# A change to a kernel

A Trainium2 kernel in Tile. Each change is traced through the code before it is run; then its result is given, and at the end why.

## The inputs

From the reference program:

~~~python
D_MODEL = 2048
BATCH = 1
SEQ = 256
DEPTH = 2
HEAD_DIM = 128
N_HEADS = D_MODEL // HEAD_DIM
A_Q_HEADS = N_HEADS // 2
A_KV_HEADS = A_Q_HEADS // 4
A_HALF_WINDOW = 128
B_HEADS = N_HEADS - A_Q_HEADS
B_CONFIGS = ((128, 1), (512, 4), (2048, 16))
C_HEADS = N_HEADS
GRID_W = 64
NA_KH = 8
NA_KW = 16
RMS_EPS = 1e-5
NEG = -1e30
A_Q_COLS = A_Q_HEADS * HEAD_DIM
A_KV_COLS = A_KV_HEADS * HEAD_DIM
B_COLS = B_HEADS * HEAD_DIM
AB_WIDTH = A_Q_COLS + B_COLS
AB_SPLITS = (A_Q_COLS,
             A_Q_COLS + A_KV_COLS,
             A_Q_COLS + 2 * A_KV_COLS,
             A_Q_COLS + 2 * A_KV_COLS + B_COLS,
             A_Q_COLS + 2 * A_KV_COLS + 2 * B_COLS,
             A_Q_COLS + 2 * A_KV_COLS + 3 * B_COLS)
AB_IN_COLS = A_Q_COLS + 2 * A_KV_COLS + 3 * B_COLS + AB_WIDTH
C_WIDTH = C_HEADS * HEAD_DIM
C_IN_COLS = 4 * C_WIDTH
DEPTH_2 = 1
POOL_WINDOWS = (2, 4, 8, 16)
POOL_GROUPS = 4
POOL_GROUP_DIM = D_MODEL // 16
GDN_HEAD_DIM = 128
GDN_CONV = 4
def setup_inputs(seed=0):
    out = dict(first_inputs(seed))
    for name, value in second_inputs(seed + 1).items():
        if name != "x":
            out[name + "_2"] = value
    return out
def setup_inputs(seed=0):
    import zlib
    import numpy as np
    out = dict(_drawn_inputs(seed))
    spreads = {}
    factors = {'ln_ab': 7.675,
     'sink_a': 4.877,
     'ln_c': 8.0,
     'rpb_c': 4.262,
     'norm1_w_2': 3.823,
     'pool_b_2': 64.0,
     'gdn_norm_w_2': 23.605,
     'lru_conv_b_2': 10.573,
     'lru_ba_2': 200.0,
     'lru_bx_2': 198.16,
     'norm2_w_2': 12.386,
     'final_norm_w_2': 22.687,
     'pool_scale_2': 7.782}
    for name, (base, spread) in spreads.items():
        noise = np.random.default_rng([zlib.crc32(name.encode()), seed]).standard_normal(out[name].shape)
        drawn = base * np.exp(spread * noise) if base else spread * noise
        out[name] = __import__('jax').numpy.asarray(drawn.astype(out[name].dtype))
    for name, factor in factors.items():
        out[name] = (out[name] * factor).astype(out[name].dtype)
    return out
~~~

## The kernel

This version passes the check below.

~~~python
from collections import deque
from contextlib import ExitStack
import numpy as np
import concourse.bass as bass
from concourse import mybir
F32 = mybir.dt.float32
F32R = mybir.dt.float32r
AF = mybir.ActivationFunctionType
ALU = mybir.AluOpType
AX = mybir.AxisListType.X
D = 2048
T = 256
P = 128
KT = D // P
HD = 128
NEG = -1e30
QK_SCALE = HD ** -0.5
GDN_H = 6
LRU_B = 6
POOL_G = 4
FF = 3 * D
FT = FF // P
PCOL = {}
_n = 0
for _name, _w in (("ln_ab", 16), ("ln_c", 16), ("ln_f", 16), ("norm1", 16), ("norm2", 16), ("fin", 16),
                  ("gconv", 72), ("lconv", 24), ("lconv_b", 6), ("lba", 6), ("lbx", 6), ("llam", 6),
                  ("pb", 4), ("psc", 4), ("fconv", 144), ("gnorm", 1)):
    PCOL[_name] = _n
    _n += _w
NP = _n
RCOL = {"sink": 0, "alog": 8, "dtb": 14}
NR = 20
CCOL = {}
_n = 0
for _name, _w in (("ident", 128), ("incl", 128), ("after", 128), ("m1", 128), ("m2", 128), ("m4", 128),
                  ("m8", 128), ("m16", 128), ("m32", 128), ("ones", 1), ("cmask", 64), ("cnt", 64)):
    CCOL[_name] = _n
    _n += _w
NCONST = _n
LEVELS = (1, 2, 4, 8, 16, 32)
ORDER_2 = [(0, 0), (1, 0), (0, 1), (1, 1), (0, 2), (3, 0), (0, 3), (3, 1), (0, 4), (3, 2), (0, 5), (1, 2), (2, 0),
           (1, 3), (2, 1), (3, 3), (2, 2), (3, 4), (2, 3), (3, 5), (1, 4), (1, 5)]
def tile_kernel(tc, a, out, upto="out"):
    nc = tc.nc
    V, S, G, PE = nc.vector, nc.scalar, nc.gpsimd, nc.tensor
    with ExitStack() as ctx:
        pool = ctx.enter_context(tc.tile_pool(name="sb", bufs=1))
        psum = ctx.enter_context(tc.tile_pool(name="ps", bufs=1, space=bass.MemoryType.PSUM))
        ctx.enter_context(tc.manual_schedule())
        counter = [0]
        NT, ND, NG = 30, 7, 14
        def sb(shape, tag, bufs=1, dtype=F32):
            counter[0] += 1
            return pool.tile(shape, dtype, tag=tag, name=f"{tag}_{counter[0]}", bufs=bufs)
        def tmp(*shape):
            t = sb([P, T], "t", NT)
            if not shape:
                return t
            return t.rearrange("p (a b) -> p a b", a=shape[0])
        phase = ctx.enter_context(ExitStack())
        att_pool = phase.enter_context(tc.tile_pool(name="att", bufs=1))
        late = {}
        def wide():
            counter[0] += 1
            return att_pool.tile([P, 2 * T + 8], F32, tag="d", name=f"d_{counter[0]}", bufs=ND)
        def gtile():
            if not late:
                phase.close()
                late["pool"] = ctx.enter_context(tc.tile_pool(name="late", bufs=1))
            counter[0] += 1
            return late["pool"].tile([P, T], F32, tag="g", name=f"g_{counter[0]}", bufs=NG)
        def ps(tag, bufs):
            counter[0] += 1
            return psum.tile([P, 2 * T], F32, tag=tag, name=f"{tag}_{counter[0]}", bufs=bufs)
        NRAW, NWHL, AHEAD, LOAD = 3, 10, 2, 4
        NQ, KQ = 4, KT // 4
        const = sb([P, NCONST], "const")
        par = sb([P, NP], "par")
        rows = sb([P, NR], "rows")
        neghalf = sb([P, 16], "neghalf")
        V.memset(neghalf, -0.5)
        S.activation(sb([P, 1], "first"), neghalf[:, :1], AF.Copy)
        def cst(name, w=P):
            return const[:, CCOL[name]:CCOL[name] + w]
        ident = cst("ident")
        ones = cst("ones", 1)
        def col(name, i=0):
            c = PCOL[name] + i
            return par[:, c:c + 1]
        def cols_of(name, n):
            return par[:, PCOL[name]:PCOL[name] + n]
        units = []
        hooks = {}
        def unit(w, hl, evac, kind="F", quick=False):
            units.append({"i": len(units), "w": w, "hl": hl, "evac": evac, "kind": kind, "quick": quick,
                          "whl": [None] * NQ})
        def at_load(f, after=0):
            hooks.setdefault(len(units) + after, []).append(f)
        def load_quarter(u, q):
            if q == 0:
                u["raw"] = sb([P, KT, P], "raw", NRAW)
            s = slice(KQ * q, KQ * (q + 1))
            nc.sync.dma_start(u["raw"][:, s, :], u["w"][:, s, :])
        def load_unit(u):
            if u["kind"] == "S":
                raw = sb([P, KT, 12], "raw12")
                nc.sync.dma_start(raw, u["w"])
            else:
                raw = sb([P, KT, P], "raw", NRAW)
                for j in range(2):
                    s = slice(j * KT // 2, (j + 1) * KT // 2)
                    nc.sync.dma_start(raw[:, s, :], u["w"][:, s, :])
            u["raw"] = raw
            for f in hooks.pop(u["i"], []):
                f()
        def split_unit(u, q):
            n = 12 if u["kind"] == "S" else P
            if u["kind"] == "S":
                w = sb([P, KQ, 2, 12], "whl12", NQ, F32R)
            else:
                w = sb([P, KQ, 2, P], "whl", NWHL, F32R)
            r = u["raw"][:, KQ * q:KQ * (q + 1), :]
            S.activation(w[:, :, 0, :], r, AF.Copy)
            V.tensor_sub(w[:, :, 1, :], r, w[:, :, 0, :].bitcast(F32))
            u["whl"][q] = w
        def mm_unit(u, q):
            if q == 0:
                u["acc"] = ps("s" if u["i"] < 2 else "t", 2) if u["i"] < 4 else ps("acc", 3)
            acc, w, hl = u["acc"], u["whl"][q], u["hl"]
            for j in range(KQ):
                k = KQ * q + j
                if u["kind"] == "F":
                    PE.matmul(acc, lhsT=w[:, j, 0, :], rhs=hl[k], start=(k == 0), stop=False)
                    PE.matmul(acc[:, T:], lhsT=w[:, j, 1, :], rhs=hl[k][:, :T], start=False, stop=(k == KT - 1))
                elif u["kind"] == "G":
                    o = acc[:, :T]
                    PE.matmul(o, lhsT=w[:, j, 0, :], rhs=hl[k][:, :T], start=(k == 0), stop=False)
                    PE.matmul(o, lhsT=w[:, j, 0, :], rhs=hl[k][:, T:], start=False, stop=False)
                    PE.matmul(o, lhsT=w[:, j, 1, :], rhs=hl[k][:, :T], start=False, stop=(k == KT - 1))
                else:
                    PE.matmul(acc[:24, :], lhsT=w[:, j, :, :], rhs=hl[k], start=(k == 0), stop=(k == KT - 1))
        tasks = []
        evacs, hold = [], []
        tasks_early = []
        def step(l):
            for g in list(l):
                if next(g, "end") == "end":
                    l.remove(g)
        def queue(pending, width, more):
            live = []
            while True:
                while pending and len(live) < width:
                    live.append(pending.popleft())
                for g in list(live):
                    if next(g, "end") == "end":
                        live.remove(g)
                if not live and not pending and not more():
                    return
                yield
        x4 = [sb([P, KQ, T], f"x{i}") for i in range(NQ)]
        x = [x4[i // KQ][:, i % KQ, :] for i in range(KT)]
        def hl_tile():
            return sb([P, 2 * T], "hl", 34, F32R)
        def make_hl(src, g):
            t = hl_tile()
            S.activation(t[:, :T], src, AF.Copy, scale=g)
            V.scalar_tensor_tensor(t[:, T:], src, g, t[:, :T].bitcast(F32), op0=ALU.mult, op1=ALU.subtract)
            return t
        def sumsq(acc, src, first, scale=1.0):
            if first:
                S.activation(acc, src, AF.Square, scale=scale)
            else:
                sq = tmp()
                S.activation(sq, src, AF.Square, scale=scale)
                V.tensor_add(acc, acc, sq)
        def token_sums(p, at, acc):
            for t in range(2):
                PE.matmul(p[:, at + t:at + t + 1], lhsT=acc[:, t * P:(t + 1) * P], rhs=ones, start=True,
                          stop=True)
        def rsqrt_cols(dst, src, scale, eps):
            V.tensor_scalar(dst, src, scale, eps, op0=ALU.mult, op1=ALU.add)
            G.tensor_tensor(dst, dst, neghalf[:, :dst.shape[-1]], op=ALU.pow)
        def spread(p, at, c):
            for t in range(2):
                PE.transpose(p[:, at + t * P:at + (t + 1) * P], c[:, t:t + 1].to_broadcast([P, P]), ident)
        def row_tile(p, at):
            r = tmp()
            S.activation(r, p[:, at:at + T], AF.Copy)
            return r
        def small(n, bufs=4):
            return sb([P, n], f"c{n}", bufs)
        def norm_task(acc, res, eps):
            yield
            p = ps("aux", 1)
            token_sums(p, 0, acc)
            res["col"] = c = small(2, 8)
            rsqrt_cols(c, p[:, :2], 1.0 / D, eps)
            yield
            yield
            p = ps("aux", 1)
            spread(p, 0, c)
            res["row"] = row_tile(p, 0)
        def product(u):
            b = tmp()
            S.activation(b, u["acc"][:, T:], AF.Copy)
            V.tensor_add(b, b, u["acc"][:, :T])
            return b
        def proj_out(u, rn):
            if u["kind"] == "G":
                b = tmp()
                V.tensor_mul(b, u["acc"][:, :T], rn["row"])
                return b
            b = product(u)
            V.tensor_mul(b, b, rn["row"])
            return b
        def transposed(src):
            p = ps("aux", 1)
            for t in range(2):
                PE.transpose(p[:, t * P:(t + 1) * P], src[:, t * P:(t + 1) * P], ident)
            return row_tile(p, 0).rearrange("p (t d) -> p t d", t=2)
        def silu2(z):
            th = tmp()
            S.activation(th, z, AF.Tanh, scale=0.5)
            V.scalar_tensor_tensor(th, th, 1.0, z, op0=ALU.add, op1=ALU.mult)
            return th
        def residual(u, i):
            if u["kind"] == "F":
                V.tensor_add(x[i], x[i], u["acc"][:, T:])
            V.tensor_add(x[i], x[i], u["acc"][:, :T])
        def conv(src, name, taps, stride, i):
            c = tmp()
            S.activation(c, src, AF.Copy, scale=col(name, (taps - 1) * stride + i))
            for d in range(1, taps):
                V.scalar_tensor_tensor(c[:, d:], src[:, :T - d], col(name, (taps - 1 - d) * stride + i), c[:, d:],
                                       op0=ALU.mult, op1=ALU.add)
                yield
            return c
        class Gated:
            def __init__(self, y, i):
                self.y, self.i = y, i
                self.zs = self.o = None
            def merge(self):
                if self.zs is not None and self.o is not None:
                    V.tensor_mul(self.o, self.o, self.zs)
                    yield
                    self.y[self.i] = make_hl(self.o, 0.5)
            def take_z(self, u, rn):
                z = proj_out(u, rn)
                yield
                self.zs = silu2(z)
                yield
                yield from self.merge()
            def take_o(self, o):
                self.o = o
                yield from self.merge()
        def head(gated, q, k, v, bias, sink=None):
            n = T + 1 if sink is not None else T
            p = ps("s", 2)
            for t in range(2):
                PE.matmul(p[:, t * T:(t + 1) * T], lhsT=q[:, t * P:(t + 1) * P], rhs=k, start=True, stop=True)
            w = wide()
            s = w[:, :2 * T + 2].rearrange("p (t s) -> p t s", t=2)
            V.scalar_tensor_tensor(s[:, :, :T], p.rearrange("p (t s) -> p t s", t=2), QK_SCALE, bias,
                                   op0=ALU.mult, op1=ALU.add)
            if sink is not None:
                for t in range(2):
                    G.tensor_copy(s[:, t, T:], sink)
            m = small(2, 8)
            V.tensor_reduce(m, s[:, :, :n], axis=AX, op=ALU.max, negate=True)
            yield
            l = small(2, 8)
            for t in range(2):
                S.activation(s[:, t, :n], s[:, t, :n], AF.Exp, bias=m[:, t:t + 1], accum_out=l[:, t:t + 1])
            V.reciprocal(l, l)
            for t in range(2):
                V.tensor_scalar(s[:, t, :T], s[:, t, :T], l[:, t:t + 1], None, op0=ALU.mult)
            yield
            yield
            pt = ps("t", 2)
            for j in range(2):
                for t in range(2):
                    PE.transpose(pt[:, j * T + t * P:j * T + (t + 1) * P], s[:, t, j * P:(j + 1) * P], ident)
            w = wide()
            ptt = w[:, :2 * T].rearrange("p (j q) -> p j q", j=2)
            S.activation(ptt, pt.rearrange("p (j q) -> p j q", j=2), AF.Copy)
            yield
            yield
            po = ps("t", 2)
            for j in range(2):
                PE.matmul(po[:, :T], lhsT=v[:, j, :], rhs=ptt[:, j, :], start=(j == 0), stop=(j == 1))
            o = row_tile(po, 0)
            yield
            yield from gated.take_o(o)
        keep = {}
        def ev_keep(key, rn):
            def f(u):
                keep[key] = proj_out(u, rn)
                return
                yield
            return f
        def ev_v(key, rn):
            def f(u):
                v = proj_out(u, rn)
                yield
                yield
                keep[key] = transposed(v)
            return f
        def ev_q(gated, rn, kk, kv, kb, sink=None):
            def f(u):
                q = proj_out(u, rn)
                yield
                yield
                tasks.append(head(gated, q, keep[kk], keep[kv], keep[kb], sink))
            return f
        def ev_z(gated, rn):
            return lambda u: gated.take_z(u, rn)
        rn_ab, rn_c, rn_f, rn_1, rn_2, rn_o = {}, {}, {}, {}, {}, {}
        hl_ab, y_ab, hl_c, y_c, hl_1, mix, hl_2 = ([None] * KT for _ in range(7))
        g_ab = [Gated(y_ab, h) for h in range(16)]
        W = a["w_ab"]
        def ab_bias(h):
            def f():
                w = wide()
                b = w[:, :2 * T].rearrange("p (t s) -> p t s", t=2)
                nc.sync.dma_start(b, a["ab_bias"][h])
                keep["bias", h] = b
            return f
        def ab_q(h):
            at_load(ab_bias(h))
            if h < 8:
                g = h // 4
                sink = rows[:, RCOL["sink"] + h:RCOL["sink"] + h + 1]
                unit(W[h], hl_ab, ev_q(g_ab[h], rn_ab, ("k", g), ("v", g), ("bias", h), sink))
            else:
                unit(W[12 + h - 8], hl_ab, ev_q(g_ab[h], rn_ab, ("k", h), ("v", h), ("bias", h)))
        def ab_z(h):
            unit(W[36 + h], hl_ab, ev_z(g_ab[h], rn_ab), quick=(h == 15))
        for g in range(2):
            unit(W[8 + g], hl_ab, ev_keep(("k", g), rn_ab))
            unit(W[10 + g], hl_ab, ev_v(("v", g), rn_ab))
            for j in range(4):
                ab_q(4 * g + j)
                if g == 1 and j > 0:
                    ab_z(j - 1)
        for h in range(8, 16):
            unit(W[20 + h - 8], hl_ab, ev_keep(("k", h), rn_ab))
            unit(W[28 + h - 8], hl_ab, ev_v(("v", h), rn_ab))
            ab_q(h)
            ab_z(h - 5)
        for h in range(11, 16):
            ab_z(h)
        def stat(name, i, scale=1.0):
            if i == 0:
                keep[name] = tmp()
            sumsq(keep[name], x[i], i == 0, scale)
        def ev_res_c(i):
            def f(u):
                residual(u, i)
                yield
                hl_c[i] = make_hl(x[i], col("ln_c", i))
                yield
                stat("ss", i)
                if i == KT - 1:
                    tasks.append(norm_task(keep["ss"], rn_c, 1e-5))
            return f
        for i in range(KT):
            unit(a["w_oab"][i], y_ab, ev_res_c(i), quick=(i == KT - 1))
        g_c = [Gated(y_c, h) for h in range(16)]
        g01 = sb([P, KT], "g01")
        dram = ctx.enter_context(tc.tile_pool(name="dram", bufs=1, space=bass.MemoryType.DRAM))
        rel = dram.tile([16, 64, 7, 64], F32, name="rel")
        def c_rel(i):
            def f():
                r = a["rpb"]
                nc.sync.dma_start(rel[:, :, i, :], bass.AP(tensor=r.tensor, offset=r.offset + (i + 4) * 31 + 15,
                                                           ap=[[465, 16], [-1, 64], [1, 64]]))
            return f
        for i in range(7):
            hooks.setdefault(20 + 2 * i, []).append(c_rel(i))
        def c_bias(h):
            def f():
                w = wide()
                for row in range(4):
                    t, r2 = row // 2, row % 2
                    nc.sync.dma_start(w[r2 * 64:(r2 + 1) * 64, t * T:(t + 1) * T],
                                      rel[h, :, 3 - row:7 - row, :].rearrange("c i w -> c (i w)"))
                b = w[:, :2 * T].rearrange("p (n w) -> p n w", n=8)
                m = cst("cmask", 64).unsqueeze(1).to_broadcast([P, 8, 64])
                keep["cb", h] = (w, b, m)
            return f
        def ev_kc(h):
            def f(u):
                keep["k", h] = proj_out(u, rn_c)
                yield
                w, b, m = keep["cb", h]
                V.tensor_add(b, b, m)
                keep["bias", h] = w[:, :2 * T].rearrange("p (t s) -> p t s", t=2)
            return f
        def ev_res_1(i):
            def f(u):
                residual(u, i)
                if i == 0:
                    V.tensor_mul(g01, cols_of("ln_f", KT), cols_of("norm1", KT))
                yield
                hl_1[i] = make_hl(x[i], g01[:, i:i + 1])
                yield
                stat("ss", i)
                yield
                stat("ss1", i, col("ln_f", i))
                if i == KT - 1:
                    tasks.append(norm_between())
            return f
        def norm_between():
            yield
            p = ps("aux", 1)
            token_sums(p, 0, keep["ss"])
            token_sums(p, 2, keep["ss1"])
            cf, c1, s1 = small(2, 8), small(2, 8), small(2, 8)
            V.tensor_scalar(s1, p[:, 2:4], 1.0 / D, None, op0=ALU.mult)
            rsqrt_cols(cf, p[:, :2], 1.0 / D, 1e-5)
            V.tensor_mul(s1, s1, cf)
            V.tensor_mul(s1, s1, cf)
            rsqrt_cols(c1, s1, 1.0, 1e-6)
            V.tensor_mul(c1, c1, cf)
            yield
            yield
            p = ps("aux", 1)
            spread(p, 0, c1)
            spread(p, T, cf)
            rn_1["col"], rn_1["row"] = c1, row_tile(p, 0)
            rn_1["res"] = row_tile(p, T)
        W = a["w_c"]
        if upto != "ab":
            lag = 3
            for h in range(16):
                at_load(c_bias(h))
                unit(W[16 + h], hl_c, ev_kc(h))
                unit(W[32 + h], hl_c, ev_v(("v", h), rn_c))
                unit(W[h], hl_c, ev_q(g_c[h], rn_c, ("k", h), ("v", h), ("bias", h)))
                if h >= lag:
                    unit(W[48 + h - lag], hl_c, ev_z(g_c[h - lag], rn_c))
            for h in range(16 - lag, 16):
                unit(W[48 + h], hl_c, ev_z(g_c[h], rn_c), quick=(h == 15))
            for i in range(KT):
                unit(a["w_oc"][i], y_c, ev_res_1(i), quick=(i == KT - 1))
        W = a["w_2"]
        if upto in ("m", "f", "out"):
            def ev_abt(u):
                acc = u["acc"]
                lh = [tmp(), tmp()]
                for i in range(2):
                    S.activation(lh[i][:24, :], acc[:24, i * T:(i + 1) * T], AF.Copy)
                yield
                yield
                p = ps("aux", 1)
                for i in range(2):
                    for t in range(2):
                        PE.transpose(p[:, 48 * i + 24 * t:48 * i + 24 * t + 24], lh[i][:24, t * P:(t + 1) * P],
                                     ident[:24, :24])
                pv = p[:, :96].rearrange("p (i t c) -> p i t c", i=2, t=2)
                ab = small(24, 2).rearrange("p (t c) -> p t c", t=2)
                S.activation(ab, pv[:, 0, :, 12:], AF.Copy)
                V.tensor_add(ab, ab, pv[:, 1, :, :12])
                V.tensor_add(ab, ab, pv[:, 0, :, :12])
                for t in range(2):
                    V.tensor_scalar(ab[:, t, :], ab[:, t, :], rn_1["col"][:, t:t + 1], None, op0=ALU.mult)
                yield
                tasks.append(gdn_small(ab))
            cc = {}
            def softplus(dst, y, shape):
                def t():
                    counter[0] += 1
                    return sb(shape, f"sp{counter[0]}")
                n, e, r, q, h = t(), t(), t(), t(), t()
                V.tensor_scalar(n, y, -1.0, None, op0=ALU.mult)
                V.tensor_tensor(n, n, y, op=ALU.min)
                S.activation(e, n, AF.Exp)
                yield
                V.tensor_scalar(r, e, 2.0, None, op0=ALU.add)
                V.reciprocal(r, r)
                yield
                V.tensor_mul(r, r, e)
                V.tensor_mul(q, r, r)
                V.tensor_scalar(h, q, 1.0 / 15, 1.0 / 13, op0=ALU.mult, op1=ALU.add)
                for d in (11, 9, 7, 5, 3, 1):
                    yield
                    V.tensor_mul(h, h, q)
                    V.tensor_scalar(h, h, 1.0 / d, None, op0=ALU.add)
                yield
                V.tensor_mul(h, h, r)
                V.tensor_scalar(n, y, 0.0, None, op0=ALU.max)
                V.scalar_tensor_tensor(dst, h, 2.0, n, op0=ALU.mult, op1=ALU.add)
            def gdn_small(ab):
                n = 2 * GDN_H
                three = [P, 2, GDN_H]
                for name in ("inc", "g", "beta", "beta_h", "wk", "kd"):
                    cc[name] = sb(three, "gs_" + name)
                dtb = rows[:, RCOL["dtb"]:RCOL["dtb"] + GDN_H].unsqueeze(1).to_broadcast(three)
                alog = rows[:, RCOL["alog"]:RCOL["alog"] + GDN_H]
                V.tensor_add(cc["inc"], ab[:, :, :GDN_H], dtb)
                yield from softplus(cc["inc"], cc["inc"], three)
                yield
                ea = sb([P, GDN_H], "gs_ea")
                S.activation(ea, alog, AF.Exp)
                S.activation(cc["beta"], ab[:, :, GDN_H:], AF.Tanh, scale=0.5)
                V.scalar_tensor_tensor(cc["inc"], cc["inc"], -1.0, ea.unsqueeze(1).to_broadcast(three),
                                       op0=ALU.mult, op1=ALU.mult)
                V.tensor_scalar(cc["beta"], cc["beta"], 0.5, 0.5, op0=ALU.mult, op1=ALU.add)
                V.tensor_scalar(cc["beta_h"], cc["beta"], 0.5, None, op0=ALU.mult)
                yield
                yield
                p = ps("aux", 1)
                PE.matmul(p[:, :n], lhsT=cst("incl"), rhs=cc["inc"].rearrange("p t h -> p (t h)"), start=True, stop=True)
                PE.matmul(p[:, n:2 * n], lhsT=cst("after"), rhs=cc["inc"].rearrange("p t h -> p (t h)"),
                          start=True, stop=True)
                pv = p[:, :2 * n].rearrange("p (k t h) -> p k t h", k=2, t=2)
                S.activation(cc["g"], pv[:, 0], AF.Copy)
                S.activation(cc["wk"], pv[:, 0], AF.Exp)
                S.activation(cc["kd"], pv[:, 1], AF.Exp)
                V.tensor_mul(cc["wk"], cc["wk"], cc["beta"])
            g_g = [Gated(mix, POOL_G + h) for h in range(GDN_H)]
            g_l = [None] * LRU_B
            gdn_wait = deque()
            gdn_left = [GDN_H]
            def ev_gconv(key, which, h):
                def f(u):
                    b = proj_out(u, rn_1)
                    yield
                    c = yield from conv(b, "gconv", 4, 18, which * GDN_H + h)
                    yield
                    keep[key, h] = silu2(c)
                    if which == 2:
                        yield
                        gdn_left[0] -= 1
                        gdn_wait.append(gdn(h))
                        if h == 0:
                            tasks.append(queue(gdn_wait, 2, lambda: gdn_left[0] > 0))
                return f
            def two(tile):
                return tile.rearrange("p (t c) -> p t c", t=2)
            def half(tile, b, which):
                return tile.rearrange("p (n two b) -> p n two b", two=2, b=b)[:, :, which, :]
            def gdn(h):
                tg = "s" if h % 2 == 0 else "t"
                def pt():
                    return ps(tg, 2)
                def hcol(name, t):
                    return cc[name][:, t, h:h + 1]
                kp, qp, vp = keep["gk", h], keep["gq", h], keep["gv", h]
                sk, sq = tmp(), tmp()
                S.activation(sk, kp, AF.Square)
                S.activation(sq, qp, AF.Square)
                yield
                yield
                p = pt()
                token_sums(p, 0, sk)
                token_sums(p, 2, sq)
                r4 = small(4, 6)
                rsqrt_cols(r4, p[:, :4], 1.0, 4e-6)
                q2 = small(2, 8)
                p = pt()
                for t in range(2):
                    PE.transpose(p[:, t * P:(t + 1) * P], vp[:, t * P:(t + 1) * P], ident)
                rv = gtile()
                for t in range(2):
                    S.activation(rv[:, t * P:(t + 1) * P], p[:, t * P:(t + 1) * P], AF.Copy, scale=hcol("beta_h", t))
                yield
                yield
                p = pt()
                spread(p, 0, r4[:, :2])
                for t in range(2):
                    PE.transpose(p[:, T + t * P:T + (t + 1) * P], hcol("g", t).to_broadcast([P, P]), ident)
                kn = gtile()
                V.tensor_mul(kn, kp, p[:, :T])
                e, eg = gtile(), tmp()
                for t in range(2):
                    s = slice(t * P, (t + 1) * P)
                    S.activation(e[:, s], p[:, T + t * P:T + (t + 1) * P], AF.Relu, scale=-1.0, bias=hcol("g", t))
                S.activation(eg, p[:, T:], AF.Exp)
                S.activation(e, e, AF.Exp, scale=-1.0)
                V.tensor_mul(q2, r4[:, 2:4], r4[:, 2:4])
                yield
                egl = small(4, 6)
                V.tensor_copy(egl, eg.rearrange("p (j c) -> p j c", c=64)[:, :, 63])
                V.tensor_mul(two(e), two(e), cst("incl").unsqueeze(1).to_broadcast([P, 2, P]))
                yield
                p = pt()
                for t in range(2):
                    s = slice(t * P, (t + 1) * P)
                    PE.transpose(p[:, s], kn[:, s], ident)
                rk, kd = gtile(), gtile()
                for t in range(2):
                    s = slice(t * P, (t + 1) * P)
                    S.activation(rk[:, s], p[:, s], AF.Copy, scale=hcol("wk", t))
                    S.activation(kd[:, s], p[:, s], AF.Copy, scale=hcol("kd", t))
                qd = gtile()
                V.tensor_mul(qd, qp, eg)
                yield
                p = pt()
                for t in range(2):
                    s = slice(t * P, (t + 1) * P)
                    PE.matmul(p[:, T + t * P:T + (t + 1) * P], lhsT=kn[:, s], rhs=qp[:, s], start=True, stop=True)
                    PE.transpose(p[:, s], hcol("beta", t).to_broadcast([P, P]), ident)
                at = gtile()
                V.tensor_mul(at, p[:, T:], e)
                V.tensor_mul(e, e, p[:, :T])
                yield
                yield
                p = pt()
                for t in range(2):
                    s = slice(t * P, (t + 1) * P)
                    PE.matmul(p[:, s], lhsT=kn[:, s], rhs=kn[:, s], start=True, stop=True)
                V.tensor_mul(e, e, p[:, :T])
                def level(b, o=None):
                    o = tmp() if o is None else o
                    V.tensor_mul(two(o), two(e), cst(f"m{b}").unsqueeze(1).to_broadcast([P, 2, P]))
                    return o
                ti, wi = level(1, gtile()), tmp()
                V.scalar_tensor_tensor(two(ti), two(ti), -1.0, ident.unsqueeze(1).to_broadcast([P, 2, P]),
                                       op0=ALU.mult, op1=ALU.add)
                yield
                yield
                p = pt()
                for t in range(2):
                    s = slice(t * P, (t + 1) * P)
                    PE.transpose(p[:, s], ti[:, s], ident)
                S.activation(wi, p[:, :T], AF.Copy)
                o = level(2)
                yield
                yield
                for b in LEVELS[1:]:
                    p = pt()
                    for t in range(2):
                        s = slice(t * P, (t + 1) * P)
                        PE.matmul(p[:, s], lhsT=o[:, s], rhs=wi[:, s], start=True, stop=True)
                    xx = row_tile(p, 0)
                    if b < 32:
                        o = level(2 * b)
                    yield
                    p = pt()
                    for t in range(2):
                        s = slice(t * P, (t + 1) * P)
                        d = slice(t * 64, (t + 1) * 64)
                        PE.matmul(p[:, d].rearrange("p (n b) -> p n b", b=b), lhsT=xx[:, s],
                                  rhs=half(ti[:, s], b, 1), start=True, stop=True)
                        if b < 32:
                            d = slice(P + t * 64, P + (t + 1) * 64)
                            PE.matmul(p[:, d].rearrange("p (n b) -> p n b", b=b), lhsT=ti[:, s],
                                      rhs=half(xx[:, s], b, 0), start=True, stop=True)
                    if b < 32:
                        v = half(wi, b, 0)
                        V.tensor_sub(v, v, p[:, P:T].rearrange("p (n b) -> p n b", b=b))
                    v = half(ti, b, 1)
                    V.tensor_sub(v, v, p[:, :P].rearrange("p (n b) -> p n b", b=b))
                    yield
                p = pt()
                for t in range(2):
                    s = slice(t * P, (t + 1) * P)
                    PE.matmul(p[:, s], lhsT=rk[:, s], rhs=ti[:, s], start=True, stop=True)
                nw = gtile()
                S.activation(nw, p[:, :T], AF.Copy, scale=-1.0)
                yield
                yield
                st, vn, oo = None, tmp(2), tmp(2)
                for j in range(4):
                    t, r = j // 2, slice(j % 2 * 64, j % 2 * 64 + 64)
                    cs = slice(j * 64, (j + 1) * 64)
                    p = pt()
                    PE.matmul(p[r, :P], lhsT=ti[:, cs], rhs=rv[:, t * P:(t + 1) * P], start=True, stop=(j == 0))
                    if j > 0:
                        PE.matmul(p[r, :P], lhsT=nw[:, cs], rhs=st, start=False, stop=True)
                    S.activation(vn[r, t, :], p[r, :P], AF.Copy)
                    yield
                    if j == 0:
                        yield
                    p = pt()
                    if j > 0:
                        PE.matmul(p[r, :P], lhsT=qd[:, cs], rhs=st, start=True, stop=False)
                    PE.matmul(p[r, :P], lhsT=at[r, cs], rhs=vn[r, t, :], start=(j == 0), stop=True)
                    if j < 3:
                        PE.matmul(p[:, P:T], lhsT=kd[r, t * P:(t + 1) * P], rhs=vn[r, t, :], start=True, stop=True)
                    if j == 0:
                        st = sb([P, P], "gdn_state", 4)
                        S.activation(st, p[:, P:T], AF.Copy)
                    elif j < 3:
                        s2 = sb([P, P], "gdn_state", 4)
                        V.scalar_tensor_tensor(s2, st, egl[:, j:j + 1], p[:, P:T], op0=ALU.mult, op1=ALU.add)
                        st = s2
                    S.activation(oo[r, t, :], p[r, :P], AF.Copy)
                    yield
                ms = small(2, 8)
                sq = tmp(2)
                for t in range(2):
                    S.activation(sq[:, t, :], oo[:, t, :], AF.Square, accum_out=ms[:, t:t + 1])
                yield
                V.tensor_mul(ms, ms, q2)
                rsqrt_cols(ms, ms, 1.0 / (HD * HD), 1e-6)
                yield
                yield
                V.scalar_tensor_tensor(ms, ms, HD ** -0.5, r4[:, 2:4], op0=ALU.mult, op1=ALU.mult)
                yield
                for t in range(2):
                    S.activation(oo[:, t, :], oo[:, t, :], AF.Copy, scale=ms[:, t:t + 1])
                yield
                yield
                yield
                p = pt()
                for t in range(2):
                    PE.transpose(p[:, t * P:(t + 1) * P], oo[:, t, :], ident)
                y = tmp()
                S.activation(y, p[:, :T], AF.Copy, scale=col("gnorm"))
                yield
                yield from g_g[h].take_o(y)
            lru_c = {}
            def lru_small():
                y, sp = sb([P, LRU_B], "ls_y"), sb([P, LRU_B], "ls_sp")
                V.tensor_scalar(y, cols_of("llam", LRU_B), -1.0, None, op0=ALU.mult)
                yield from softplus(sp, y, [P, LRU_B])
                lru_c["m"] = sb([P, LRU_B], "ls_m")
                V.tensor_scalar(lru_c["m"], sp, -2.0, None, op0=ALU.mult)
                lru_c["m2"] = sb([P, LRU_B], "ls_m2")
                V.tensor_scalar(lru_c["m2"], sp, -4.0, None, op0=ALU.mult)
                for n in ("lba", "lbx"):
                    lru_c[n] = sb([P, LRU_B], "ls_" + n)
                    V.tensor_scalar(lru_c[n], cols_of(n, LRU_B), 0.5, None, op0=ALU.mult)
            def lru_load(j):
                def f():
                    w = tmp(2)
                    nc.sync.dma_start(w[:, 0, :], a["lru_wa"][j])
                    nc.sync.dma_start(w[:, 1, :], a["lru_wx"][j])
                    keep["lw", j] = w
                return f
            def ev_xr(j):
                def f(u):
                    b = proj_out(u, rn_1)
                    yield
                    c = yield from conv(b, "lconv", 4, LRU_B, j)
                    V.tensor_scalar(c, c, col("lconv_b", j), None, op0=ALU.add)
                    yield
                    yield
                    yield
                    tasks.append(lru_gates(j, c))
                return f
            def lru_gates(j, xc):
                w = keep["lw", j]
                p = ps("aux", 1)
                for i in range(2):
                    PE.matmul(p[:, i * T:(i + 1) * T], lhsT=w[:, i, :], rhs=xc, start=True, stop=True)
                tr, ti = tmp(), tmp()
                m, m2 = lru_c["m"][:, j:j + 1], lru_c["m2"][:, j:j + 1]
                S.activation(tr, p[:, :T], AF.Tanh, scale=0.5, bias=lru_c["lba"][:, j:j + 1])
                S.activation(ti, p[:, T:], AF.Tanh, scale=0.5, bias=lru_c["lbx"][:, j:j + 1])
                yield
                w = tmp()
                S.activation(w, tr, AF.Exp, scale=m2, bias=m2)
                S.activation(tr, tr, AF.Tanh, scale=m, bias=m)
                V.scalar_tensor_tensor(ti, ti, 1.0, xc, op0=ALU.add, op1=ALU.mult)
                yield
                b = tmp()
                V.scalar_tensor_tensor(b, w, 1.0, ti, op0=ALU.add, op1=ALU.mult)
                V.tensor_scalar(tr, tr, -0.25, 1e-30, op0=ALU.mult, op1=ALU.max)
                yield
                first = small(1, 8)
                V.tensor_scalar(first, ti[:, :1], 0.5, None, op0=ALU.mult)
                keep["lru", j] = (tr, w, b, first)
                if j % 3 == 2:
                    yield
                    for i in range(j - 2, j + 1):
                        S.activation(keep["lru", i][0], keep["lru", i][0], AF.Sqrt)
                    for i in range(j - 2, j + 1):
                        tr, w, b, first = keep["lru", i]
                        V.tensor_mul(b, b, tr)
                        V.tensor_copy(b[:, :1], first)
                        yield
                        hh = tmp()
                        V.tensor_tensor_scan(hh, w, b, initial=0.0, op0=ALU.mult, op1=ALU.add)
                        yield
                        yield from g_l[i].take_o(hh)
            class GatedGelu(Gated):
                def take_z(self, u, rn):
                    g = proj_out(u, rn)
                    yield
                    c = tmp()
                    S.activation(c, g, AF.Square, scale=0.044715 ** 0.5)
                    V.scalar_tensor_tensor(c, c, 1.0, g, op0=ALU.add, op1=ALU.mult)
                    yield
                    S.activation(c, c, AF.Tanh, scale=(2.0 / np.pi) ** 0.5)
                    V.scalar_tensor_tensor(c, c, 1.0, g, op0=ALU.add, op1=ALU.mult)
                    self.zs = c
                    yield
                    yield from self.merge()
            for j in range(LRU_B):
                g_l[j] = GatedGelu(mix, POOL_G + GDN_H + j)
            def pool_load(g):
                def f():
                    w = sb([P, P], "pool_w", 3)
                    nc.sync.dma_start(w, a["pool_w"][g])
                    keep["pw", g] = w
                return f
            def ev_pool(g):
                def f(u):
                    x0 = proj_out(u, rn_1)
                    yield
                    c = x0
                    for i in range(g + 1):
                        n = 1 << i
                        d = tmp()
                        S.activation(d[:, :n], c[:, :n], AF.Copy)
                        V.tensor_add(d[:, n:], c[:, n:], c[:, :T - n])
                        c = d
                    e = small(16, 2)
                    V.tensor_mul(e, c[:, :16], const[:, CCOL["cnt"] + 16 * g:CCOL["cnt"] + 16 * (g + 1)])
                    V.scalar_tensor_tensor(c, c, 1.0 / (2 << g), x0, op0=ALU.mult, op1=ALU.subtract)
                    V.tensor_sub(c[:, :16], e, x0[:, :16])
                    yield
                    yield
                    tasks.append(pool_out(g, c))
                return f
            def pool_out(g, d):
                p = ps("aux", 1)
                PE.matmul(p[:, :T], lhsT=keep["pw", g], rhs=d, start=True, stop=True)
                y = tmp()
                V.tensor_scalar(y, p[:, :T], col("pb", g), col("psc", g), op0=ALU.add, op1=ALU.mult)
                yield
                mix[g] = make_hl(y, 1.0)
            tasks_early.append(lru_small)
            for h0 in range(0, GDN_H, 2):
                for which, key, w0 in ((1, "gk", 10), (0, "gq", 4), (2, "gv", 16)):
                    for h in (h0, h0 + 1):
                        if (which, h) == (1, 1):
                            unit(a["w_abt"], hl_1, ev_abt, "S")
                        unit(W[w0 + h], hl_1, ev_gconv(key, which, h), "G")
            def xr(j):
                at_load(lru_load(j), 2)
                unit(W[28 + j], hl_1, ev_xr(j), "G")
            def gdn_z(h):
                unit(W[22 + h], hl_1, ev_z(g_g[h], rn_1), "G", quick=(h == GDN_H - 1))
            def pools(g):
                at_load(pool_load(g), 2)
                unit(W[g], hl_1, ev_pool(g), "G")
            def gr(j):
                unit(W[34 + j], hl_1, ev_z(g_l[j], rn_1), "G")
            for f, i in ORDER_2:
                (xr, gdn_z, pools, gr)[f](i)
            def ev_res_2(i):
                def f(u):
                    V.scalar_tensor_tensor(x[i], x[i], col("ln_f", i), rn_1["res"], op0=ALU.mult, op1=ALU.mult)
                    residual(u, i)
                    yield
                    hl_2[i] = make_hl(x[i], col("norm2", i))
                    yield
                    stat("ss", i)
                    if i == KT - 1:
                        tasks.append(norm_task(keep["ss"], rn_2, 1e-6))
                return f
            for i in range(KT):
                unit(a["w_o2"][i], mix, ev_res_2(i), quick=(i == KT - 1))
        if upto in ("f", "out"):
            hid = [[None] * KT for _ in range(FT // KT)]
            def ev_gate(i):
                def f(u):
                    b = proj_out(u, rn_2)
                    yield
                    c = yield from conv(b, "fconv", 3, FT, i)
                    yield
                    S.activation(c, c, AF.Gelu_apprx_tanh)
                    V.tensor_mul(c, c, rn_2["row"])
                    keep["gate", i] = c
                return f
            def ev_val(i):
                def f(u):
                    b = product(u)
                    V.tensor_mul(b, b, keep["gate", i])
                    yield
                    hid[i // KT][i % KT] = make_hl(b, 1.0)
                return f
            def ev_down(g, i):
                def f(u):
                    residual(u, i)
                    if g == FT // KT - 1:
                        yield
                        stat("ss", i)
                        yield
                        if upto == "out":
                            S.activation(x[i], x[i], AF.Copy, scale=col("fin", i))
                        if i == KT - 1:
                            tasks.append(finish_out())
                    return
                    yield
                return f
            def finish_out():
                p = ps("aux", 1)
                token_sums(p, 0, keep["ss"])
                c = small(2, 8)
                rsqrt_cols(c, p[:, :2], 1.0 / D, 1e-6)
                p = ps("s", 2)
                spread(p, 0, c)
                if upto == "out":
                    r = p[:, :T].unsqueeze(1).to_broadcast([P, KQ, T])
                    for q in range(NQ):
                        V.tensor_mul(x4[q], x4[q], r)
                        nc.sync.dma_start(out[:, KQ * q:KQ * (q + 1), :], x4[q])
                return
                yield
            def up(i):
                unit(a["w_up"][i], hl_2, ev_gate(i))
                unit(a["w_up"][FT + i], hl_2, ev_val(i), quick=(i == FT - 1))
            for g in range(FT // KT):
                for i in range(KT * g + (1 if g else 0), KT * (g + 1)):
                    up(i)
                if KT * (g + 1) < FT:
                    up(KT * (g + 1))
                for i in range(KT):
                    unit(a["w_dn"][g * KT + i], hid[g], ev_down(g, i), quick=(g == FT // KT - 1 and i == KT - 1))
        nc.sync.dma_start(cols_of("ln_ab", KT), a["par"][:, :KT])
        for q in range(NQ):
            nc.sync.dma_start(x4[q], a["x"][:, KQ * q:KQ * (q + 1), :])
            load_quarter(units[0], q)
            load_quarter(units[1], q)
        for u in units[2:LOAD]:
            load_unit(u)
            if u["i"] == 2:
                nc.sync.dma_start(const, a["const"])
                nc.sync.dma_start(par[:, KT:], a["par"][:, KT:])
                r = a["rowpar"]
                nc.sync.dma_start(rows, bass.AP(tensor=r.tensor, offset=r.offset, ap=[[0, P], [1, NR]]))
        for q in range(NQ):
            for i in range(KQ * q, KQ * (q + 1)):
                hl_ab[i] = make_hl(x[i], col("ln_ab", i))
            for u in units[:2]:
                split_unit(u, q)
                mm_unit(u, q)
        for q in range(NQ):
            split_unit(units[2], q)
        def first_norm():
            for i in range(KT):
                stat("ss", i)
                yield
            yield
            yield from norm_task(keep["ss"], rn_ab, 1e-5)
        tasks.append(first_norm())
        for f in tasks_early:
            hold.append(f())
        last, held = None, deque()
        for n, u in enumerate(units + [None]):
            if n + LOAD < len(units):
                load_unit(units[n + LOAD])
            for q in range(NQ):
                step(tasks)
                if u is not None and n >= 2:
                    mm_unit(u, q)
                if q == 0 and last is not None:
                    held.append(last)
                if held and "row" in rn_ab:
                    done = held.popleft()
                    evacs.append(done["evac"](done))
                    tasks.extend(hold)
                    hold.clear()
                    while done["quick"] and evacs:
                        step(evacs)
                step(evacs)
                if 2 < n + AHEAD < len(units):
                    split_unit(units[n + AHEAD], q)
            last = u
        while tasks or evacs:
            step(tasks)
            step(evacs)
        if upto != "out":
            for i in range(KT):
                nc.sync.dma_start(out[:, i, :], x[i])
def tiles(w):
    k, n = w.shape
    return np.ascontiguousarray(w.reshape(k // P, P, n // P, P).transpose(2, 1, 0, 3))
def cols(v):
    return v.reshape(-1, P).T
def shape_constants():
    c = {}
    pos = np.arange(T)
    rel = pos[None, :] - pos[:, None]
    slopes = np.exp2(-8.0 * np.arange(1, 17, dtype=np.float32) / np.float32(16)).astype(np.float32)
    dist = np.abs(rel).astype(np.float32)
    n = (np.abs(rel) <= 64) * 1.0 + ((rel % 4 == 0) & (np.abs(rel) <= 256)) + ((rel % 16 == 0) & (np.abs(rel) <= 1024))
    with np.errstate(divide="ignore"):
        logn = np.log(n)
    b = np.zeros((16, T, T), np.float32)
    for h in range(16):
        v = -slopes[h] * dist
        b[h] = np.where(np.abs(rel) <= 128, v, NEG) if h < 8 else np.where(n > 0, v + logn, NEG)
    c["ab_bias"] = np.ascontiguousarray(b.reshape(16, 2, P, T).transpose(0, 2, 1, 3))
    k = np.zeros((P, NCONST), np.float32)
    k[:, CCOL["ident"]:CCOL["ident"] + P] = np.eye(P)
    k[:, CCOL["ones"]] = 1.0
    s, t = np.arange(P)[:, None], np.arange(P)[None, :]
    same = s // 64 == t // 64
    k[:, CCOL["incl"]:CCOL["incl"] + P] = same & (s <= t)
    k[:, CCOL["after"]:CCOL["after"] + P] = same & (s > t)
    for b in LEVELS:
        c0 = CCOL[f"m{b}"]
        k[:, c0:c0 + P] = (s // (2 * b) == t // (2 * b)) & (s // b % 2 == 0) & (t // b % 2 == 1)
    cq, w = np.arange(P)[:, None] % 64, np.arange(64)[None, :]
    start = np.clip(cq - 8, 0, 48)
    k[:, CCOL["cmask"]:CCOL["cmask"] + 64] = np.where((w >= start) & (w < start + 16), 0.0, NEG)
    for g, win in enumerate((2, 4, 8, 16)):
        k[:, CCOL["cnt"] + 16 * g:CCOL["cnt"] + 16 * (g + 1)] = 1.0 / np.minimum(np.arange(16) + 1, win)
    c["const"] = k
    return c
def layout(i):
    f = {n: np.asarray(v) for n, v in i.items()}
    out = {"x": np.ascontiguousarray(f["x"].reshape(T, KT, P).transpose(2, 1, 0))}
    out["w_ab"] = tiles(f["w_in_ab"][0])
    out["w_oab"] = tiles(f["w_out_ab"][0])
    out["w_c"] = tiles(f["w_in_c"][0])
    out["w_oc"] = tiles(f["w_out_c"][0])
    out["rpb"] = np.ascontiguousarray(f["rpb_c"][0])
    w = f["w_in_2"][0]
    ab = POOL_G * P + 4 * GDN_H * P
    out["w_2"] = np.concatenate([tiles(w[:, :ab]), tiles(w[:, ab + 2 * GDN_H:])], axis=0)
    out["w_abt"] = np.ascontiguousarray(w[:, ab:ab + 2 * GDN_H].reshape(KT, P, 2 * GDN_H).transpose(1, 0, 2))
    out["w_o2"] = tiles(f["w_out_2"][0])
    out["w_up"] = tiles(f["ffn_up_2"][0])
    dn = f["ffn_down_2"][0]
    out["w_dn"] = np.concatenate([tiles(dn[g * D:(g + 1) * D]) for g in range(FF // D)], axis=0)
    out["lru_wa"] = np.ascontiguousarray(f["lru_wa_2"][0])
    out["lru_wx"] = np.ascontiguousarray(f["lru_wx_2"][0])
    out["pool_w"] = np.ascontiguousarray(f["pool_w_2"][0])
    p = {"ln_ab": f["ln_ab"][0], "ln_c": f["ln_c"][0], "ln_f": f["ln_f"], "norm1": f["norm1_w_2"][0],
         "norm2": f["norm2_w_2"][0], "fin": f["final_norm_w_2"], "gconv": f["gdn_conv_w_2"][0].reshape(-1),
         "lconv": f["lru_conv_w_2"][0].reshape(-1), "lconv_b": f["lru_conv_b_2"][0], "lba": f["lru_ba_2"][0],
         "lbx": f["lru_bx_2"][0], "llam": f["lru_lambda_2"][0], "pb": f["pool_b_2"][0].reshape(-1),
         "psc": f["pool_scale_2"][0], "fconv": f["ffn_conv_w_2"][0].reshape(-1), "gnorm": f["gdn_norm_w_2"][0]}
    out["par"] = np.ascontiguousarray(np.concatenate([cols(p[n]) for n in PCOL], axis=1))
    out["rowpar"] = np.concatenate([f["sink_a"][0], f["gdn_a_log_2"][0], f["gdn_dt_bias_2"][0]])
    out.update(shape_constants())
    return out
def kernel(**inputs):
    import concourse.bacc as bacc
    import concourse.tile as tile
    from concourse.bass_utils import run_bass_kernel_spmd
    arrays = layout(inputs)
    nc = bacc.Bacc("TRN2", target_bir_lowering=False, num_devices=1)
    args = {n: nc.dram_tensor(n, v.shape, mybir.dt.from_np(v.dtype), kind="ExternalInput").ap()
            for n, v in arrays.items()}
    out = nc.dram_tensor("out", (P, KT, T), F32, kind="ExternalOutput").ap()
    with tile.TileContext(nc) as tc:
        tile_kernel(tc, args, out)
    r = run_bass_kernel_spmd(nc, [arrays], core_ids=[0])
    got = r.results[0]["out"]
    return np.ascontiguousarray(got.transpose(2, 1, 0)).reshape(1, T, D)
~~~

## The check

Each version is built for the chip and then run in the instruction-level simulator with its race detector on. The run must end, and the outputs must be finite and agree with the reference within bounds. A version can fail by a data race, a semaphore race, a deadlock, NaN or inf, wrong values, a read of memory that it has not written, or a refusal by the build. The simulator fills memory that was never written with NaN and refuses most reads of bytes that still belong to an earlier tile. Tile gives a tile its slot at its first write; tiles of one tag take their slots in the order in which the code first writes them, while other ready work may be reordered; a deadlock over slots is found when the kernel is built.

## Change 1, to the kernel above

~~~diff
--- before.py
+++ after.py
@@ -937,6 +937,7 @@
                 stat("ss", i)
                 yield
             yield
+            yield
             yield from norm_task(keep["ss"], rn_ab, 1e-5)
         tasks.append(first_norm())
         for f in tasks_early:
@@ -951,7 +952,7 @@
                     mm_unit(u, q)
                 if q == 0 and last is not None:
                     held.append(last)
-                if held and "row" in rn_ab:
+                if held and "row" in rn_ab and (q % 2 == 0 or len(held) < 2):
                     done = held.popleft()
                     evacs.append(done["evac"](done))
                     tasks.extend(hold)
~~~

### Trace

1. Hunk 1: `first_norm` gains one bare `yield` before `norm_task`. This delays the "aux" PSUM work and `rn_ab["row"]` by one `step(tasks)`.
   Hunk 2: the pop from `held` now also needs `q % 2 == 0 or len(held) < 2`. It shifts the emission of every early evacuation, and so the readers of PSUM tiles tagged "s", "t" and "acc". No shape, index or hand-written semaphore changes.

2. When does the row appear? `step(tasks)` runs once per (n, q), so its call number is 4n+q+1. Calls 1 to 16 emit `stat` 0 to 15. Call 17 stops at the old yield, 18 at the new one, 19 at `norm_task`'s first yield. Call 20 does token sums and `rsqrt_cols`, 21 idles, and 22 writes `res["row"]`. Call 22 is n=5, q=1; before the change it was call 21, n=5, q=0. The "aux" tiles (1 buffer) are each read before the next is written, so the delay alone leaves them sound.

3. Which units wait in `held`? `last` is appended at q=0 of the next n, so at n=5, q=0 it holds units 0 to 4.
   Before the change: pops of 0,1,2,3 at n=5, then 4 and 5 at n=6, q=0 and q=1.
   After: n=5, q=1 has five entries and odd q, no pop. q=2 pops 0; q=3 none. n=6: 5 is appended, q=0 pops 1, q=2 pops 2. n=7: 6 is appended, q=0 pops 3, q=2 pops 4. n=8: pops 5 and 6. n=9: q=0 pops 7, q=1 has one entry and pops 8. Steady state follows.

4. Do the first PSUM tiles survive? `u["acc"] = ps("s" if u["i"] < 2 else "t", 2) if u["i"] < 4 else ps("acc", 3)`. Units 0,1 hold "s" and 2,3 hold "t". The first `head` comes at n=7, q=1, after unit 0's evacuation at n=5, q=2, so its "s" tile has a slot. That closes.

5. Do three "acc" slots suffice? Unit 4 first writes at n=4, unit 5 at n=5, unit 6 at n=6. Unit 7's first matmul, at n=7, q=0, needs unit 4's slot. In the loop, `mm_unit(u, q)` precedes the pop, and unit 4 is popped only at n=7, q=2. Its readers, `S.activation(b, u["acc"][:, T:], AF.Copy)` and `V.tensor_add(b, b, u["acc"][:, :T])`, are emitted after unit 7's quarters 0, 1 and 2. In the passing order unit 4 was evacuated at n=6, q=0, a whole unit earlier.

6. Could ScalarE and VectorE still reach those readers while TensorE is held? Unit 2's `ev_q` runs its projection at n=6, q=2, yields at q=3, and appends `head` at n=7, q=0. Unit 1's `ev_v` stored the v tile at n=6, q=2, so the lookup is valid. At n=7, q=1 `head` emits its score matmuls behind unit 7's quarter 0 on TensorE. It then emits `V.scalar_tensor_tensor(s[:, :, :T], p...` and `V.tensor_reduce`, which need those scores. At n=7, q=2 VectorE's `tensor_add` for unit 4 stands behind them.

7. The Trainium skill's PSUM page states that matmuls start and complete in program order and that VectorE's queue is strict FIFO. `manual_schedule()` keeps the written order. The circle is: unit 7's matmul needs unit 4's slot; that needs unit 4's `tensor_add`; that needs head 0's score read; that needs head 0's matmul; that stands behind unit 7's matmul. ScalarE adds another: head 0's `Exp`, emitted at n=7, q=2 before unit 4's copy, needs the negated maximum.

8. Could the weight splits hit trouble sooner? At n=7, q=0, `split_unit` of unit 9 writes "whl" tile 36, which takes the slot of tile 26, unit 6's quarter 2. Its matmuls were emitted at n=6, q=2. Tile 37 reuses unit 6's quarter 3. These close.

9. Could the Python trace fail first? Pops keep unit order, and unit 7's transposed v lands at n=9, q=2, while unit 8's head is appended at n=9, q=3. `hold` is released at the first pop, and the backlog is empty at n=9, long before any `quick` unit. No missing key appears, and no operand or shape changes.

10. The extra yield is harmless by itself. The slower drain leaves unit 4 unevacuated when a fourth "acc" tile is wanted, on every schedule that keeps the written order. The circular wait over that slot should be met first, most likely at build time, before any value is computed.

Verdict before the run: it deadlocks (chance of passing: 3 in 100).

### Result

The version deadlocked.

~~~text
DeadlockException: Deadlock detected!
Tile acc_126_627 (needed by I-628, InstMatmult from kernel.py::133) is waiting for a slot of tag 'acc' of pool 'ps' (bufs=3); all of that tag's slots are held by acc_115_555, acc_85_429, acc_94_485.
Tile raw_140_710 (needed by I-711, InstDMACopy from kernel.py::112) is waiting for a slot of tag 'raw' of pool 'sb' (bufs=3); all of that tag's slots are held by raw_114_550, raw_124_620, raw_92_480.
If the tiles on a line above must be live at the same time, raise bufs= for their tag or give some of them another tag.
  line 1045, in kernel: with tile.TileContext(nc) as tc:
~~~

## Why change 1 failed

Another version passed the same check. Against the failing version:

~~~diff
--- before.py
+++ after.py
@@ -935,7 +935,8 @@
         def first_norm():
             for i in range(KT):
                 stat("ss", i)
-                yield
+                if i % 2 == 1:
+                    yield
             yield
             yield
             yield from norm_task(keep["ss"], rn_ab, 1e-5)
@@ -952,7 +953,7 @@
                     mm_unit(u, q)
                 if q == 0 and last is not None:
                     held.append(last)
-                if held and "row" in rn_ab and (q % 2 == 0 or len(held) < 2):
+                if held and "row" in rn_ab and (q % 2 == 0 or len(held) > 4):
                     done = held.popleft()
                     evacs.append(done["evac"](done))
                     tasks.extend(hold)
~~~

The message names `acc_126_627`, waiting while `acc_85_429`, `acc_94_485` and `acc_115_555` hold all three slots. By creation order these are likely the accumulators of units 7, 4, 5 and 6.

In the failing version the row appears at n=5, q=1, with units 0 to 4 in `held`. The condition `(q % 2 == 0 or len(held) < 2)` then drains two units per n, so unit 4 is popped only at n=7, q=2. `mm_unit` opens unit 7's accumulator at n=7, q=0. Head 0's score matmuls are emitted at q=1 behind it on TensorE, and head 0's VectorE reads of those scores precede unit 4's `V.tensor_add`. The written order therefore closes a circle. The rule combines `ps("acc", 3)`, `manual_schedule()` and the Trainium skill's in-order queues.

The second line, `raw_140_710`, is likely unit 12's load waiting for unit 9's later splits, which stand behind the same block.

The repair's `if i % 2 == 1:` takes two squares per step, so the row appears at n=3, q=1 with three units held. Pops are then 0 at n=3, 1 and 2 at n=4, 3 and 4 at n=5. Unit 4 is read out at n=5, q=2, well before unit 7. That cures the circle. The new `len(held) > 4` is never true in this schedule, so the even-q throttle remains and the earlier row does the work.

On a chip. The build stops while the instructions are being ordered, so no program exists and nothing reaches a chip.

The trace in hindsight. The forecast was right. Steps 5 to 7 decided it: unit 4 popped at n=7, q=2, after unit 7's matmul and behind head 0's reads.

Step 3 is false in "n=8: pops 5 and 6. n=9: q=0 pops 7". After unit 6 leaves at q=2 one entry remains, so unit 7 goes at n=8, q=3, and unit 8 at n=9, q=0.

Step 9 inherits this: "unit 7's transposed v lands at n=9, q=2" should be q=1, and head 4 is appended at q=2, not "n=9, q=3". The lookup still succeeds, and both errors lie after the block.

The result confirms the slot shortage. The message does not print the TensorE and VectorE links; they follow from the code.

To carry over. When a change delays or throttles the evacuation of rotating PSUM accumulators under a manual schedule, list for each unit its pop and the matmul that needs its slot again, then check whether the late readers stand behind work queued after that matmul.
